# A change to a kernel

A Trainium2 kernel in raw Bass. Each change is traced through the code before it is run; then its result is given, and at the end why.

## The inputs

From the reference program:

~~~python
D_MODEL = 1024
BATCH = 1
SEQ = 256
DEPTH = 1
CHUNK = 64
N_MEM = 256
SB_HEADS = 8
SB_HEAD_DIM = 64
SB_WIDTH = SB_HEADS * SB_HEAD_DIM
SB_BLOCK = 128
CONV_CH = 256
CONV_WIDTH = 31
SSM_CH = 256
SSM_GROUP = 16
SSM_GROUPS = SSM_CH // SSM_GROUP
SSM_STATE = 64
MIX_WIDTH = SB_WIDTH + CONV_CH + SSM_CH
IN_PROJ = 3 * SB_WIDTH + 2 * CONV_CH + SSM_CH
XA_HEADS = 4
XA_HEAD_DIM = D_MODEL // XA_HEADS
XA_WIDTH = XA_HEADS * XA_HEAD_DIM
FFN_HIDDEN = ((int(math.ceil(8 * D_MODEL / 3)) + 255) // 256) * 256
EPS = 1e-6
CTX_LEN = 256
GRID_W = 64
ML_WIDTH = D_MODEL // 2
ML_HEADS = 4
ML_HEAD_DIM = ML_WIDTH // ML_HEADS
ML_CHUNK = 128
GLA_WIDTH = D_MODEL - ML_WIDTH
GLA_HEADS = 4
GLA_DV = GLA_WIDTH // GLA_HEADS
GLA_KEY_WIDTH = GLA_WIDTH // 2
GLA_DK = GLA_KEY_WIDTH // GLA_HEADS
GLA_RANK = 16
GLA_TAU = 16.0
GLA_CHUNK = 64
CONV_W = 3
MIX_WIDTH_2 = ML_WIDTH + GLA_WIDTH
P_TOTAL = sum(PROJ_WIDTHS)
PEER_HEADS = 8
PEER_NKEYS = 128
PEER_TOPK = 16
PEER_QDIM = 256
def setup_inputs(seed=0):
    out = dict(first_inputs(seed))
    for name, value in second_inputs(seed + 1).items():
        if name != "x":
            out[name + "_2"] = value
    return out
def setup_inputs(seed=0):
    import zlib
    import numpy as np
    out = dict(_drawn_inputs(seed))
    spreads = {}
    factors = {'norm_mix_g': 3.025,
     'sb_q_norm_g': 8.0,
     'sb_k_norm_g': 8.0,
     'conv_dw_b': 2.975,
     'conv_ln_g': 5.95,
     'conv_ln_b': 6.282,
     'ssm_lam_re': 8.0,
     'ssm_b_re': 2.695,
     'ssm_c_re': 2.701,
     'branch_norm_g': 3.648,
     'norm_xa_g': 8.0,
     'norm_mem_g': 8.0,
     'xa_q_norm_g': 8.0,
     'xa_k_norm_g': 8.0,
     'norm_ffn_g': 4.634,
     'ctx_2': 2.835,
     'b_mod_2': 4.27,
     'norm1_g_2': 8.0,
     'ml_norm_g_2': 200.0,
     'gla_lr_w2_2': 2.88,
     'gla_alpha_b_2': 21.824,
     'gla_norm_g_2': 41.558,
     'norm2_g_2': 64.0,
     'norm_f_g_2': 24.328,
     'c_ctx_2': 2.979,
     'ml_conv_w_2': 8.0}
    for name, (base, spread) in spreads.items():
        noise = np.random.default_rng([zlib.crc32(name.encode()), seed]).standard_normal(out[name].shape)
        drawn = base * np.exp(spread * noise) if base else spread * noise
        out[name] = jnp.asarray(drawn.astype(out[name].dtype))
    for name, factor in factors.items():
        out[name] = (out[name] * factor).astype(out[name].dtype)
    return out
~~~

## The kernel

This version passes the check below. Parts that the changes do not touch are left out, as marked.

~~~python
from contextlib import ExitStack
import concourse.bass as bass
from concourse import mybir
ALU = mybir.AluOpType
ACT = mybir.ActivationFunctionType
AX = mybir.AxisListType
F32 = mybir.dt.float32
U32 = mybir.dt.uint32
I32 = mybir.dt.int32
P = 128
D = 1024
KD = D // P
T = 256
TB = T // P
EPS = 1e-6
RING, SLOT = 6, 2048
BANKS = 4
SB_H, SB_D = 8, 64
SB_SCALE = SB_D ** -0.5
CW = 31
CLIP = 30.0
NEVER = -1e30
NS = 8
MAGIC = 12582912.0
PI_A, PI_B, PI_C = 6.28125, 0.0019350051879882812, 3.0199160505563e-07
TURN = 6.2831845
XH, XD = 4, 256
FH = 2816
FB = FH // P
MH = 4
GC = 64
NE = 128
PH, TOPK = 8, 16
COLS = {}
# ... lines 35 to 43 left out
NPAR = _at
class Products:
    def __init__(self):
        self.number, self.bank, self.takers, self.rank = {}, {}, {}, {}
        self.count, self.turn = 0, 0
        self.takes = {}
        self.in_bank = [None] * BANKS
    def add(self, key, takers, banked=True):
        assert key not in self.number, key
        self.number[key] = self.count
        self.count += 1
        self.takers[key] = takers
        before = None
# ... lines 57 to 65 left out
class Area:
    def __init__(self, ap, size):
        self.ap, self.size, self.at, self.top = ap, size, 0, 0
    def take(self, *shape, parts=P, dt=None):
        n = 1
        for s in shape:
            n *= s
        a = self.ap[0:parts, self.at:self.at + n]
        self.at += n
        assert self.at <= self.size, (self.at, self.size)
        if dt is not None:
            a = a.bitcast(dt)
        names = "abcde"[:len(shape)]
        if len(shape) > 1:
            a = a.rearrange(f"p ({' '.join(names)}) -> p {' '.join(names)}", **{n: s for n, s in zip(names, shape)})
        return a
def program(nc, d):
    plan = Products()
    items, released = [], []
    with ExitStack() as ctx:
        def sb(name, shape, dt=F32):
            t = ctx.enter_context(nc.sbuf_tensor(name, shape, dt))
            return t[tuple(slice(0, n) for n in shape)]
        def sem(name):
            return ctx.enter_context(nc.semaphore(name))
        ring = sb("ring", [P, RING, SLOT])
        x = sb("x", [P, KD, T])
        hh = sb("hh", [P, 2, KD, T])
        other, h = hh[:, 0], hh[:, 1]
        par = sb("par", [P, NPAR])
        ident = sb("ident", [P, P])
        ones = sb("ones", [P, P])
        iota = sb("iota", [P, P])
        idx = sb("idx", [P, 3, T])
        eps = sb("eps", [P, 1])
        mod = sb("mod", [P, 6, KD, 2])
        gain = sb("gain", [P, 3, KD])
        big = sb("big", [P, NE * T])
        ps = ctx.enter_context(nc.psum_tensor("ps", [P, 8, 512], F32))
        sums = ps[:, 4:8, :].rearrange("p b (h t) -> p (b h) t", t=T)
        def col(name, i=0, parts=P):
            at, n = COLS[name]
            assert i < n
            return par[0:parts, at + i:at + i + 1]
        def cols(name):
            at, n = COLS[name]
            return par[:, at:at + n]
# ... lines 113 to 198 left out
        pq = area.take(2 * PH, T)
# ... lines 200 to 208 left out
        side = area.take(2, TB, PH, TOPK, dt=U32)
        side_f = area.take(2, TB, PH, TOPK)
        hit = area.take(PH, TOPK, TOPK)
        keys3 = area.take(3, TB, PH, TOPK)
        bsum = area.take(TB, PH)
        g_all = big.rearrange("p (t e) -> p t e", e=NE)
        spare = other.rearrange("p k t -> p (k t)")
        hot = spare.rearrange("p (n s e) -> p n s e", n=8, s=2)
        std_f = spare[:, 4 * T:5 * T]
        act_e = spare[:, 0:2 * T].rearrange("p (n t) -> p n t", n=2)
        w_e = spare[:, 2 * T:4 * T].rearrange("p (n t) -> p n t", n=2)
        loaded = sem("inputs_loaded")
        in_ring = [sem(f"weights_in_slot{i}") for i in range(RING)]
        made = sem("product_made")
        drained = {"dve": sem("products_taken_by_vector"), "act": sem("products_taken_by_scalar")}
        chain = {n: sem(f"{n}_step_done") for n in ("dve", "act", "pool")}
        flags = {}
        def flag(name):
            if name not in flags:
                flags[name] = sem(name)
            return flags[name]
        def number(key):
            return plan.number[key] + 1
        class Steps:
            def __init__(self, eng, name):
                self.eng, self.name, self.n = eng, name, 0
                self.taken = 0
            def link(self, ins):
                self.n += 1
                ins.then_inc(chain[self.name], 1)
                self.eng.wait_ge(chain[self.name], self.n)
            def product(self, key):
                self.eng.wait_ge(made, number(key))
                return ps[:, plan.bank[key], :]
            def took(self, key, ins):
                self.taken += 1
                assert plan.rank[key, self.name] == self.taken, key
                ins.then_inc(drained[self.name], 1)
            def after(self, key, taker=None):
                for r in ([taker] if taker else plan.takers[key]):
                    self.eng.wait_ge(drained[r], plan.rank[key, r])
            def wait(self, name, n=1):
                self.eng.wait_ge(flag(name), n)
        block = ctx.enter_context(nc.Block())
        @block.tensor
        def _(pe):
            open_items = []
            def after(key, taker=None):
                for r in ([taker] if taker else plan.takers[key]):
                    pe.wait_ge(drained[r], plan.rank[key, r])
            def begin(key, *takers):
                before = plan.add(key, takers)
                if before is not None:
                    after(before)
                return ps[:, plan.bank[key], :]
            def weights(name, i, width=SLOT):
                n = len(items)
                items.append((name, i, width))
                released.append(None)
                open_items.append(n)
                pe.wait_ge(in_ring[n % RING], 16 * (n // RING + 1))
                return ring[:, n % RING, 0:width]
            def release():
                for n in open_items:
                    released[n] = plan.count
                open_items.clear()
            def mm(out, lhsT, rhs, start=True, stop=True):
                return nc.tensor.matmul(out, lhsT, rhs, start=start, stop=stop, skip_group_check=True)
            def project(key, takers, name, i, rhs, nk=KD, halves=2, n=T):
                bank = begin(key, *takers)
                w = weights(name, i, halves * nk * P).rearrange("p (m k c) -> p m k c", m=halves, k=nk)
                for m in range(halves):
                    for k in range(nk):
                        last = mm(bank[:, m * n:(m + 1) * n], w[:, m, k, :], rhs(k), k == 0, k == nk - 1)
                last.then_inc(made, 1)
                release()
            def total(key, parts, takers=("act",), n=T, ones_=None):
                bank = begin(key, *takers)
                for i, part in enumerate(parts):
                    last = mm(bank[:, 0:n], ones if ones_ is None else ones_, part, i == 0, i == len(parts) - 1)
                last.then_inc(made, 1)
            def tokens(key, takers, w, act, block_):
                bank = begin(key, *takers)
                for k in range(KD):
                    last = mm(bank, act[:, k, block_ * P:(block_ + 1) * P], w[k // 4][:, k % 4, :], k == 0, k == KD - 1)
                last.then_inc(made, 1)
# ... lines 295 to 304 left out
            last.then_inc(made, 1)
            pe.wait_ge(flag("h_ready"), 1)
            project("u", ("dve",), "w_in", 8, hk)
            after("b_t")
# ... lines 309 to 365 left out
            def scores(hd):
                rows = slice(64 * (hd % 2), 64 * (hd % 2) + 64)
                bank = begin(("z", hd), "dve")
                mm(bank[:, 0:T], qk[rows, 4 + hd // 2, 0:P], qk[rows, hd // 2, :])
                mm(bank[:, T:T + P], qk[rows, 4 + hd // 2, P:T], qk[rows, hd // 2, P:T]).then_inc(made, 1)
            def later(hd):
                pe.wait_ge(flag("softplus_ready"), 2 * (hd + 1))
                s = z_p[:, hd % 2, :]
                bank = begin(("later", hd), "dve")
                mm(bank[:, 0:T], lower, s[:, 0:T], True, False)
                mm(bank[:, P:T], ones, s[:, T:T + P], False, True)
                mm(bank[:, T:T + P], lower, s[:, T:T + P]).then_inc(made, 1)
            def weighted(pair):
                bank = begin(("o", pair), "act")
                for hd in (2 * pair, 2 * pair + 1):
                    pe.wait_ge(flag("sb_weights_ready"), hd + 1)
                    out = bank[64 * (hd % 2):64 * (hd % 2) + 64, :]
                    w = z_w[:, hd % 4, :]
                    vh = slice(SB_D * hd, SB_D * hd + SB_D)
                    mm(out[:, 0:T], v_sb[:, 0, vh], w[:, 0:T], True, False)
                    last = mm(out[:, P:T], v_sb[:, 1, vh], w[:, T:T + P], False, True)
                last.then_inc(made, 1)
# ... lines 388 to 428 left out
            def xa_scores(hd):
                pe.wait_ge(flag("xa_heads_ready"), hd + 1)
                bank = begin(("xs", hd), "dve", "act")
                for b in range(TB):
                    for j in range(2):
                        last = mm(bank[:, b * T:(b + 1) * T], xq[:, 2 * hd + j, b * P:(b + 1) * P], xk[:, 2 * hd + j, :],
                                  j == 0, j == 1)
                last.then_inc(made, 1)
# ... lines 437 to 476 left out
            pe.wait_ge(flag("other_ready"), 2)
            pe.wait_ge(flag("h_ready"), 4)
            def both(key, taker, w, m=P):
                bank = begin(key, taker)
                for k in range(KD):
                    last = mm(bank[0:m, :].rearrange("p (a t) -> p a t", a=2), w[:, k, :], hh[:, :, k, :], k == 0, k == KD - 1)
                last.then_inc(made, 1)
# ... lines 484 to 602 left out
            total("peer_sum", [sq[:, k, :] for k in range(KD)])
            pe.wait_ge(flag("h_ready"), 5)
            for i in range(PH):
                project(("pq", i), ("act",), "peer_wq", i, hk)
# ... lines 607 to 624 left out
            hot_ready, w_made, w_read = flag("one_hot_ready"), flag("expert_weights_made"), flag("expert_weights_read")
            def expert_weights(n, half, static):
                pe.wait_ge(hot_ready, n + 1)
                if not static:
                    pe.wait_ge(w_read, n - 1)
                for q in range(4):
                    last = mm(ps[:, half, q * NE:(q + 1) * NE], hot[:, 4 * half + q, 0, :], hot[:, 4 * half + q, 1, :])
                last.then_inc(w_made, 1)
            for half in range(2):
                expert_weights(half, half, True)
            with pe.Fori(1, T // 8) as i:
                for half in range(2):
                    expert_weights(2 * i + half, half, False)
            s_made, s_read = flag("activations_made"), flag("activations_read")
            e_ready, e_added = flag("weighted_ready"), flag("experts_added")
            pe.wait_ge(w_read, T // 4)
            def activations(c, q, n_use, static):
                slot = 2 * (q // 2)
                if q % 2 == 0:
                    pe.wait_ge(in_ring[slot], n_use(slot))
                if not (static and q < 2):
                    pe.wait_ge(s_read, c - 1)
                w = ring[:, slot, :].rearrange("p (m k e) -> p m k e", m=2, k=KD)
                for k in range(KD):
                    last = mm(ps[:, q % 2, 0:T], w[:, q % 2, k, :], h[:, k, :], k == 0, k == KD - 1)
                last.then_inc(s_made, 1)
            def add_experts(c, q, n_use, first_=False):
                slot = 2 * (q // 2) + 1
                if q % 2 == 0:
                    pe.wait_ge(in_ring[slot], n_use(slot))
                pe.wait_ge(e_ready, c + 1)
                w = ring[:, slot, (q % 2) * D:(q % 2 + 1) * D]
                for m in range(KD):
                    last = mm(sums[:, m, :], w[:, m * P:(m + 1) * P], w_e[:, q % 2, :], first_ and m % 2 == 0, False)
                last.then_inc(e_added, 1)
            before = {s_: 16 * len([n for n in range(len(items)) if n % RING == s_]) for s_ in range(4)}
            for q in range(4):
                activations(q, q, lambda s_: before[s_] + 16, True)
                if q:
                    add_experts(q - 1, q - 1, lambda s_: before[s_] + 16, q == 1)
            with pe.Fori(1, NE // 4) as i:
                use = lambda s_: 16 * i + (before[s_] + 16)
                for q in range(4):
                    activations(4 * i + q, q, use, False)
                    add_experts(4 * i + (q - 1), (q - 1) % 4, use)
            add_experts(NE - 1, 3, None)
            pe.wait_ge(flag("squares_ready"), 12)
            total("final_sum", [h[:, k, :] for k in range(KD)])
        @block.sync
        def _(sp):
            sp.dma_start(par[:, :], d["par"]).then_inc(loaded, 16)
            sp.dma_start(ssb, d["ssm_bc"]).then_inc(flag("ssm_bc_loaded"), 16)
            sp.dma_start(x[:, :, :], d["x"]).then_inc(flag("x_loaded"), 16)
            sp.dma_start(other, d["mem"]).then_inc(flag("mem_loaded"), 16)
            for n, (name, i, width) in enumerate(items):
                if (name, i) == ("xa_wo", 0):
                    sp.wait_ge(made, number(("xv", 1, 1)))
                    sp.dma_start(other, d["ctx"]).then_inc(flag("ctx_loaded"), 16)
                if n >= RING:
                    sp.wait_ge(made, released[n - RING])
                sp.dma_start(ring[:, n % RING, 0:width], d[name][i]).then_inc(in_ring[n % RING], 16)
            last_in = {s_: max(n for n in range(len(items)) if n % RING == s_) for s_ in range(4)}
            s_made, e_added = flag("activations_made"), flag("experts_added")
            def load_experts(pair, p):
                sp.dma_start(ring[:, 2 * p, :], d["peer_u"][pair]).then_inc(in_ring[2 * p], 16)
            def load_outputs(pair, p):
                sp.dma_start(ring[:, 2 * p + 1, :], d["peer_v"][pair]).then_inc(in_ring[2 * p + 1], 16)
            for p in range(2):
                sp.wait_ge(made, released[last_in[2 * p]])
                load_experts(p, p)
                sp.wait_ge(made, released[last_in[2 * p + 1]])
                load_outputs(p, p)
            with sp.Fori(1, NE // 4) as i:
                for p in range(2):
                    sp.wait_ge(s_made, 4 * i + (2 * p - 2))
                    load_experts(2 * i + p, p)
                    sp.wait_ge(e_added, 4 * i + (2 * p - 2))
                    load_outputs(2 * i + p, p)
            sp.wait_ge(flag("output_ready"), 1)
            sp.dma_start(d["out"], x).then_inc(flag("stored"), 16)
            sp.wait_ge(flag("stored"), 16)
        @block.vector
        def _(dve):
            v = nc.vector
# ... lines 709 to 712 left out
            def rounded_off(out, f, tmp):
                link(v.tensor_scalar(tmp, f, MAGIC, None, ALU.add))
                link(v.tensor_scalar(tmp, tmp, MAGIC, None, ALU.subtract))
                link(v.tensor_tensor(out, f, tmp, ALU.subtract))
            def reciprocal_std(key, n=T, at=0):
                s.after(key, "act")
                r = std[:, at, 0:n]
                link(v.reciprocal(r, r))
                return r
# ... lines 722 to 774 left out
            for k in range(KD):
                last = v.scalar_tensor_tensor(h[:, k, :], x[:, k, :], col("mix_g", k), r, ALU.mult, ALU.mult)
            last.then_inc(flag("h_ready"), 1)
            bank = s.product("u")
            s.took("u", v.tensor_copy(u.rearrange("p a t -> p (a t)"), bank))
# ... lines 780 to 811 left out
            for j in range(CW):
                for a in range(2):
# ... lines 814 to 818 left out
                    ins.then_inc(flag("taps_done"), 1)
                    dve.wait_ge(flag("taps_done"), max(1, 2 * j + a))
            for g in range(6):
                bank = s.product(("mod", g))
# ... lines 823 to 853 left out
            def logits(hd):
                bank = s.product(("z", hd))
                s.took(("z", hd), v.tensor_scalar(z_s[:, hd % 2, :], bank[:, 0:384], SB_SCALE, None, ALU.mult))
                s.after(("z", hd))
                v.tensor_scalar(z_e[:, hd % 2, :], z_s[:, hd % 2, :], CLIP, None, ALU.min).then_inc(flag("z_clipped"), 1)
            def softplus(hd):
                s.wait("z_log_ready", hd + 1)
                v.tensor_tensor(z_p[:, hd % 2, :], z_s[:, hd % 2, :], z_e[:, hd % 2, :], ALU.max)\
                    .then_inc(flag("z_max_ready"), 1)
            def exponents(hd):
                bank = s.product(("later", hd))
                if hd >= 4:
                    dve.wait_ge(made, number(("o", (hd - 4) // 2)))
                s.took(("later", hd), v.tensor_tensor(z_w[:, hd % 4, :], z_s[:, hd % 2, :], bank[:, 0:384],
                                                           ALU.subtract))
                s.after(("later", hd))
# ... lines 870 to 891 left out
            def add_to_x(key, i):
                bank = s.product((key, i))
                two = x[:, 2 * i:2 * i + 2, :].rearrange("p a t -> p (a t)")
                s.took((key, i), v.tensor_tensor(two, two, bank, ALU.add))
            for i in range(4):
                add_to_x("mix_out", i)
            def normed(key, src, dst, gain, at):
                r = reciprocal_std(key, T, at)
                for k in range(KD):
                    last = v.scalar_tensor_tensor(dst[:, k, :], src[:, k, :], col(gain, k), r, ALU.mult, ALU.mult)
                return last
# ... lines 903 to 917 left out
            def top(hd):
                bank = s.product(("xs", hd)).rearrange("p (b t) -> p b t", b=2)
                s.took(("xs", hd), v.tensor_reduce(xs[:, hd, 0:2], bank, AX.X, ALU.max))
                s.after(("xs", hd), "dve")
                v.tensor_scalar(xs[:, hd, 2:4], xs[:, hd, 0:2], -1.0 / 16, None, ALU.mult).then_inc(flag("xa_max_ready"), 1)
            def shares(hd):
                s.after(("xs", hd), "act")
                link(v.reciprocal(xs[:, hd, 6:8], xs[:, hd, 4:6]))
                for b in range(TB):
                    last = v.tensor_scalar(xp[:, hd % 2, b, :], xp[:, hd % 2, b, :], xs[:, hd, 6 + b:7 + b], None, ALU.mult)
                last.then_inc(flag("xa_probs_ready"), 1)
            def outputs(hd):
                bank = s.product(("xo", hd))
                s.took(("xo", hd), v.tensor_copy(xo[:, 2 * hd:2 * hd + 2, :].rearrange("p a t -> p (a t)"), bank))
# ... lines 932 to 939 left out
            def modulated(key, src, dst, which, at, g_, shift, done):
                r = reciprocal_std(key, T, at)
                for k in range(KD):
                    last = v.scalar_tensor_tensor(dst[:, k, :], src[:, k, :], gain[:, g_, k:k + 1], r, ALU.mult, ALU.mult)
                link(last)
                for k in range(KD):
                    last = v.tensor_scalar(dst[:, k, :], dst[:, k, :], mod[:, shift, k, which:which + 1], None, ALU.add)
                last.then_inc(flag(done), 1)
# ... lines 948 to 999 left out
            def running(dst, src, r, part, backwards, op, initial, by):
                lo, hi = part
                a, b = dst[r, lo:hi], src[r, lo:hi]
                if backwards:
                    a, b = a[:, ::-1], b[:, ::-1]
                return v.tensor_tensor_scan(a, one(r) if by is None else b, b, initial, *op)
# ... lines 1006 to 1059 left out
            def decays(hd):
                for dr in range(2):
                    bank = s.product(("row", hd, dr))
                    s.after(("row", hd, dr), "act")
                    r = 32 * dr + hd
                    for b in range(4):
                        last = v.tensor_scalar(dec[:, hd % 2, dr, b, :], bank[:, 0:T], gcol[:, b, r:r + 1], 0.0,
                                               ALU.add, ALU.min)
                    s.took(("row", hd, dr), last)
# ... lines 1069 to 1148 left out
            NONE = -3.0e38
            def top16(values, indices, src, rest):
                link(v.max(values[:, 0:8], src))
                v.max_index(indices[:, 0:8], values[:, 0:8], src)
                link(v.match_replace(rest, values[:, 0:8], src, NONE))
                link(v.max(values[:, 8:16], rest))
                return v.max_index(indices[:, 8:16], values[:, 8:16], rest)
# ... lines 1156 to 1181 left out
                link(v.tensor_reduce(bsum[:, b], w3, AX.X, ALU.add))
                link(v.reciprocal(bsum[:, b], bsum[:, b]))
                v.tensor_tensor(w3, w3, bsum[:, b].unsqueeze(2).broadcast_to([P, PH, TOPK]), ALU.mult)\
                    .then_inc(flag("picked"), 1)
            s.after(("keys3", 0), "act")
            s.after(("keys3", 1), "act")
            hot_ready, w_made = flag("one_hot_ready"), flag("expert_weights_made")
            def one_hot(t, half):
                for q in range(4):
                    at = t + q
                    k1, k2, wt = (idx[:, i, bass.ds(at, 1)] for i in range(3))
                    v.tensor_scalar(hot[:, 4 * half + q, 0, :], iota, k1, wt, ALU.is_equal, ALU.mult)
                    last = v.tensor_scalar(hot[:, 4 * half + q, 1, :], iota, k2, None, ALU.is_equal)
                last.then_inc(hot_ready, 1)
            for half in range(2):
                one_hot(4 * half, half)
            with dve.Fori(1, T // 8) as i:
                for half in range(2):
                    dve.wait_ge(w_made, 2 * i + (half - 1))
                    one_hot(8 * i + 4 * half, half)
            s_read, e_ready, e_added = flag("activations_read"), flag("weighted_ready"), flag("experts_added")
            dve.wait_ge(w_made, T // 4)
            def weighted(c, q, static):
                dve.wait_ge(s_read, c + 1)
                if not (static and q < 2):
                    dve.wait_ge(e_added, c - 1)
                v.tensor_tensor(w_e[:, q % 2, :], act_e[:, q % 2, :], g_all[:, :, bass.ds(c, 1)].rearrange("p t o -> p (t o)"),
                                ALU.mult).then_inc(e_ready, 1)
            dve.wait_ge(flag("expert_weights_read"), T // 4)
            for q in range(4):
                weighted(q, q, True)
            with dve.Fori(1, NE // 4) as i:
                for q in range(4):
                    weighted(4 * i + q, q, False)
            dve.wait_ge(e_added, NE)
            for k in range(KD):
                last = v.scalar_tensor_tensor(x[:, k, :], sums[:, k, :], mod[:, 5, k, 0:1], x[:, k, :], ALU.mult, ALU.add)
            last.then_inc(flag("x_final"), 1)
            s.after("final_sum", "act")
            r = std_f
# ... lines 1222 to 1226 left out
        def _(act):
            a_ = nc.scalar.activation
            s = Steps(act, "act")
            def squares(dst, src):
                return a_(dst, src, ACT.Square)
            def std_of(key, count, n=T, at=0):
                bank = s.product(key)
                s.took(key, a_(std[:, at, 0:n], bank[:, 0:n], ACT.Sqrt, bias=eps[:, :], scale=1.0 / count))
            def copy_out(key, dst, src=None, scale=1.0):
                bank = s.product(key)
                s.took(key, a_(dst, bank if src is None else src(bank), ACT.Copy, scale=scale))
            def halves(bank):
                return bank.rearrange("p (a t) -> p a t", a=2)
# ... lines 1240 to 1267 left out
            s.after(("qk", 3), "act")
            a_(sm[:, 21, 0:1], sm[:, 0, 0:1], ACT.Copy).then_inc(flag("squares_ready"), 1)
            s.wait("h_ready")
            for i in range(4):
                if i >= 2:
# ... lines 1273 to 1286 left out
            def log1p_exp(hd):
                s.wait("z_clipped", hd + 1)
                z = z_e[:, hd % 2, :]
                s.link(a_(z, z, ACT.Exp))
                a_(z, z, ACT.Ln, bias=1.0).then_inc(flag("z_log_ready"), 1)
            def exp_weights(hd):
                s.wait("exponents_masked", 2 * (hd + 1))
                w = z_w[:, hd % 4, :]
                a_(w, w, ACT.Exp).then_inc(flag("sb_weights_ready"), 1)
            def heads_out(pair):
                bank = s.product(("o", pair))
                a_(mixed[:, pair, :], bank[:, 0:T], ACT.Copy)
                s.took(("o", pair), squares(sq[:, pair, :], bank[:, 0:T]))
# ... lines 1300 to 1308 left out
            s.after(("o", SB_H // 2 - 1), "act")
            a_(sm[:, 21, 0:1], sm[:, 0, 0:1], ACT.Copy).then_inc(flag("branch_squares_ready"), 1)
            std_of("ssm_sum", 256, T, 0)
            std_of("conv_sum", 256, T, 1)
            s.wait("mixed_ready", 1)
            std_of("sb_sum", 512, T, 0)
            s.wait("mem_loaded", 16)
            squares(sq, other).then_inc(flag("squares_ready"), 1)
            s.wait("mixed_ready", 3)
            std_of("mem_sum", D, T, 0)
# ... lines 1319 to 1321 left out
            def heads_raw(key, i, dst):
                bank = s.product((key, i))
                a_(dst[:, 2 * i:2 * i + 2, :], halves(bank), ACT.Copy)
                s.took((key, i), squares(sq[:, 2 * i:2 * i + 2, :], halves(bank)))
            for i in range(4):
                heads_raw("xk", i, xk)
            s.after(("xk", 3), "act")
            a_(xs[:, 0, 0:1], eps[:, :], ACT.Copy).then_inc(flag("squares_ready"), 1)
            for n in range(2):
                for b in range(TB):
                    copy_out(("xv", n, b), xv[:, b, 512 * n:512 * n + 512])
            s.wait("h_ready", 2)
            for hd in range(XH):
                if hd >= 2:
# ... lines 1336 to 1339 left out
            s.after(("xq", 3), "act")
            a_(xs[:, 0, 0:1], eps[:, :], ACT.Copy).then_inc(flag("squares_ready"), 1)
            s.wait("xk_scaled", 4)
            for hd in range(XH):
# ... lines 1344 to 1346 left out
            def exps(hd):
                s.wait("xa_max_ready", hd + 1)
                if hd >= 2:
                    act.wait_ge(made, number(("xpt", hd - 2)))
                bank = s.product(("xs", hd))
                for b in range(TB):
                    last = a_(xp[:, hd % 2, b, :], bank[:, b * T:(b + 1) * T], ACT.Exp, bias=xs[:, hd, 2 + b:3 + b],
                              scale=1.0 / 16, accum_out=xs[:, hd, 4 + b:5 + b])
                s.took(("xs", hd), last)
            exps(0)
            for hd in range(XH):
                if hd + 1 < XH:
                    exps(hd + 1)
                if hd >= 2:
                    act.wait_ge(made, number(("xo", hd - 2)))
                copy_out(("xpt", hd), xpt[:, hd % 2, :, :], halves)
            s.after(("xa_out", 3), "dve")
            squares(sq, x[:, :, :]).then_inc(flag("squares_ready"), 1)
            std_of("ffn_sum", D, T, 0)
            s.wait("ctx_loaded", 16)
            squares(sq, other).then_inc(flag("squares_ready"), 1)
            std_of("ctx_sum", D, T, 1)
            for j in range(FB):
# ... lines 1370 to 1372 left out
                s.took(("ffn", j), a_(f_e[:, j % 2, :], bank[:, 0:T], ACT.Silu))
            act.wait_ge(made, number("ctx_sum"))
            s.after(("ffn_out", FB // 2 - 1), "dve")
            act.dma_start(lr_w, d["lr_w"]).then_inc(flag("lr_loaded"), 16)
# ... lines 1377 to 1414 left out
            def exps_of_decays(hd):
                for dr in range(2):
                    bank = s.product(("row", hd, dr))
                    if hd >= 2:
                        s.after(("mn", hd - 2, dr), "dve")
                    s.took(("row", hd, dr), a_(floor[:, hd % 2, dr, :], bank[:, T:], ACT.Copy))
                    s.after(("row", hd, dr), "dve")
                    e = dec[:, hd % 2, dr]
                    a_(e, e, ACT.Exp).then_inc(flag("decays_ready"), 1)
# ... lines 1424 to 1448 left out
                if i >= 2:
                    s.wait("mix2_ready", i - 1)
                std_of(("mix2_sum", i), P, 512, i % 2)
            s.after(("mix2_out", 3), "dve")
            squares(sq, x[:, :, :]).then_inc(flag("squares_ready"), 1)
            std_of("peer_sum", D, T, 0)
            for i in range(PH):
                copy_out(("pq", i), pq[:, 2 * i:2 * i + 2, :], halves)
            for b in range(TB):
                for g in range(4):
                    copy_out(("psc", b, g), psc[:, b, 4 * g:4 * g + 4, :].rearrange("p j e -> p (j e)"))
            for b in range(TB):
                s.wait("best_ready", b + 1)
# ... lines 1462 to 1465 left out
            def keep_weights(t, n, half):
                act.wait_ge(w_made, n + 1)
                a_(g_all[:, bass.ds(t, 4), :], ps[:, half, :].rearrange("p (t e) -> p t e", e=NE), ACT.Copy).then_inc(w_read, 1)
            with act.Fori(0, T // 8) as i:
                for half in range(2):
                    keep_weights(8 * i + 4 * half, 2 * i + half, half)
            s_made, s_read, e_ready = flag("activations_made"), flag("activations_read"), flag("weighted_ready")
            act.wait_ge(w_read, T // 4)
            def activate(c, q, static):
                act.wait_ge(s_made, c + 1)
                if not (static and q < 2):
                    act.wait_ge(e_ready, c - 1)
                a_(act_e[:, q % 2, :], ps[:, q % 2, 0:T], ACT.Gelu).then_inc(s_read, 1)
            for q in range(4):
                activate(q, q, True)
            with act.Fori(1, NE // 4) as i:
                for q in range(4):
                    activate(4 * i + q, q, False)
            s.wait("x_final")
            squares(h, x[:, :, :]).then_inc(flag("squares_ready"), 1)
            bank = s.product("final_sum")
            s.took("final_sum", a_(std_f, bank[:, 0:T], ACT.Sqrt, bias=eps[:, :], scale=1.0 / D))
        @block.gpsimd
        def _(pool):
# ... lines 1490 to 1513 left out
            for i in range(2):
                link(g.tensor_scalar(rot[:, i], trig[:, i], MAGIC, None, ALU.add))
                link(g.tensor_scalar(rot[:, i], rot[:, i], MAGIC, None, ALU.subtract))
                g.tensor_tensor(trig[:, i], trig[:, i], rot[:, i], ALU.subtract).then_inc(flag("turns_ready"), 1)
            def before_query(tile, name, fill=0.0):
                for at in (0, T):
                    t = tile[:, at:at + P]
                    g.affine_select(t, t, pattern=[[1, P]], compare_op=ALU.is_gt, fill=fill, base=0,
                                    channel_multiplier=-1).then_inc(flag(name), 1)
            def mask_softplus(hd):
                s.wait("z_max_ready", hd + 1)
                before_query(z_p[:, hd % 2, :], "softplus_ready")
# ... lines 1526 to 1537 left out
            def seen(t, sign, base, n, name):
                g.affine_select(t, t, pattern=[[sign, n]], compare_op=ALU.is_ge, fill=0.0, base=base,
                                channel_multiplier=-sign).then_inc(flag(name), 1)
            for hd in range(MH):
# ... lines 1542 to 1547 left out
                seen(e[:, 1, 3, :], -1, P, T, "decays_masked")
            pool.wait_ge(made, number(("mn", MH - 1, 1)))
            g.memset(att, 0.0).then_inc(flag("att_zeroed"), 1)
            s.wait("att_zeroed")
# ... lines 1552 to 1562 left out
def blocks(w):
    k, n = w.shape
    return w.reshape(k // P, P, n // 256, 2, P).transpose(2, 1, 3, 0, 4).reshape(n // 256, P, -1)
def rows(w, k):
    kk, n = w.shape
    return w.reshape(kk // (P * k), k, P, n).transpose(0, 2, 1, 3).reshape(-1, P, k * n)
def features(a):
    t, f = a.shape
    return a.T.reshape(f // P, P, t).transpose(1, 0, 2)
def lay_out(i):
# ... lines 1573 to 1576 left out
    two = lambda a: np.concatenate([a, a]).reshape(P, 1)
    def gate_bias(a, kind):
        out = np.zeros((P, 1), np.float32)
        for dr in range(2):
            out[32 * dr:32 * dr + MH, 0] = a.reshape(2, 2, MH)[dr, kind]
        return out
# ... lines 1583 to 1620 left out
        for kind in range(2):
# ... lines 1622 to 1625 left out
    for dr in range(2):
        lr[16 * dr:16 * dr + 16, dr] = i["gla_lr_w2_2"][0][dr]
    o["lr_w"] = lr
    o["w2_out"] = blocks(i["w_out_2"][0])
    o["peer_wq"] = blocks(i["peer_wq_2"][0])
    o["peer_keys"] = i["peer_keys_2"][0].reshape(2 * PH, NE, P).transpose(2, 0, 1).reshape(1, P, -1)
    o["peer_u"] = i["peer_u_2"][0].reshape(NE, NE // 2, 2, KD, P).transpose(1, 4, 2, 3, 0).reshape(NE // 2, P, -1)
    o["peer_v"] = i["peer_v_2"][0].reshape(NE, NE // 2, 2 * D).transpose(1, 0, 2)
    return {n: np.ascontiguousarray(a) for n, a in o.items()}
def kernel(**inputs):
    import numpy as _np
    import concourse.bacc as _bacc
    from concourse import mybir as _mybir
    from concourse.bass_utils import run_bass_kernel_spmd as _run
    nc = _bacc.Bacc("TRN2", target_bir_lowering=False, num_devices=1)
    arrays, d = {}, {}
    for name, a in lay_out({n: _np.asarray(a) for n, a in inputs.items()}).items():
        arrays[f"in_{name}"] = a
        d[name] = nc.dram_tensor(f"in_{name}", a.shape, _mybir.dt.from_np(a.dtype), kind="ExternalInput").ap()
    d["out"] = nc.dram_tensor("out_0", (P, KD, T), _mybir.dt.float32, kind="ExternalOutput").ap()
    program(nc, d)
    r = _run(nc, [arrays], core_ids=[0])
    return _np.ascontiguousarray(r.results[0]["out_0"].transpose(1, 0, 2).reshape(D, T).T)[None]
~~~

## The check

Each version is built for the chip and then run in the instruction-level simulator with its race detector on. The run must end, and the outputs must be finite and agree with the reference within bounds. A version can fail by a data race, a semaphore race, a deadlock, NaN or inf, wrong values, a read of memory that it has not written, or a refusal by the build. The simulator fills memory that was never written with NaN and refuses most reads of bytes that still belong to an earlier tile. The race detector takes semaphore waits and drains, with what follows from them, as order. Queue order serves between TensorE's matmuls and transposes, except in the row-tile case below; on another engine it does not order a compute instruction's write after an earlier compute instruction's read, whatever the distance. It also counts as data races, when nothing orders them, two engines on one PSUM bank and 32-partition quadrant, reads included; two matmuls from different row tiles of one tiling mode into one bank and quadrant; and two Pool instructions in which different Q7 cores both read or both write the same 16 partitions, the cores being counted from each operand's start partition. A wait on an engine's compute instruction covers its earlier compute instructions. Most reads of SBUF or PSUM bytes last written under another tensor's name are refused, padding included.

## Change 1, to the kernel above

~~~diff
--- before.py
+++ after.py
@@ -5,6 +5,7 @@
 ACT = mybir.ActivationFunctionType
 AX = mybir.AxisListType
 F32 = mybir.dt.float32
+F32R = mybir.dt.float32r
 U32 = mybir.dt.uint32
 I32 = mybir.dt.int32
 P = 128
@@ -88,19 +89,25 @@
             return t[tuple(slice(0, n) for n in shape)]
         def sem(name):
             return ctx.enter_context(nc.semaphore(name))
-        ring = sb("ring", [P, RING, SLOT])
         x = sb("x", [P, KD, T])
-        hh = sb("hh", [P, 2, KD, T])
-        other, h = hh[:, 0], hh[:, 1]
         par = sb("par", [P, NPAR])
-        ident = sb("ident", [P, P])
         ones = sb("ones", [P, P])
-        iota = sb("iota", [P, P])
-        idx = sb("idx", [P, 3, T])
         eps = sb("eps", [P, 1])
         mod = sb("mod", [P, 6, KD, 2])
         gain = sb("gain", [P, 3, KD])
         big = sb("big", [P, NE * T])
+        shapes = {"ring": [P, RING, SLOT], "hh": [P, 2, KD, T], "tables": [P, 2, P], "idx": [P, 3, T]}
+        def views(prefix, dt):
+            with ExitStack() as place:
+                handles = {n: place.enter_context(nc.sbuf_tensor(prefix + n, shape, dt)) for n, shape in shapes.items()}
+            return {n: t[tuple(slice(0, w) for w in shapes[n])] for n, t in handles.items()}
+        whole, split = views("", F32), views("split_", F32R)
+        ring = whole["ring"]
+        hh = whole["hh"]
+        other, h = hh[:, 0], hh[:, 1]
+        tables = whole["tables"]
+        ident, iota = tables[:, 0], tables[:, 1]
+        idx = whole["idx"]
         ps = ctx.enter_context(nc.psum_tensor("ps", [P, 8, 512], F32))
         sums = ps[:, 4:8, :].rearrange("p b (h t) -> p (b h) t", t=T)
         def col(name, i=0, parts=P):
@@ -212,11 +219,17 @@
         keys3 = area.take(3, TB, PH, TOPK)
         bsum = area.take(TB, PH)
         g_all = big.rearrange("p (t e) -> p t e", e=NE)
-        spare = other.rearrange("p k t -> p (k t)")
-        hot = spare.rearrange("p (n s e) -> p n s e", n=8, s=2)
-        std_f = spare[:, 4 * T:5 * T]
-        act_e = spare[:, 0:2 * T].rearrange("p (n t) -> p n t", n=2)
-        w_e = spare[:, 2 * T:4 * T].rearrange("p (n t) -> p n t", n=2)
+        half_slots = ring.rearrange("p s (n w) -> p (s n) w", n=2)
+        hot = half_slots[:, 8:10, :].rearrange("p a w -> p (a w)").rearrange("p (n s e) -> p n s e", n=8, s=2)
+        u_tile, v_tile = half_slots[:, 0:4, :], half_slots[:, 4:8, :]
+        split_slots = split["ring"].rearrange("p s (n w) -> p (s n) w", n=2)
+        u_high, v_high = split_slots[:, 8:10, :], split_slots[:, 10:12, :]
+        u_low, v_low = split_slots[:, 0:4, :], split_slots[:, 4:8, :]
+        h_high, h_low = split["hh"][:, 0], split["hh"][:, 1]
+        act_e = idx[:, 0:2, :]
+        w_low = split["idx"][:, 0:2, :]
+        w_high = [split["idx"][:, 2, :], split["tables"].rearrange("p a b -> p (a b)")]
+        std_f = idx[:, 0, :]
         loaded = sem("inputs_loaded")
         in_ring = [sem(f"weights_in_slot{i}") for i in range(RING)]
         made = sem("product_made")
@@ -229,6 +242,8 @@
             return flags[name]
         def number(key):
             return plan.number[key] + 1
+        def emptied(slot):
+            return released[max(n for n in range(len(items)) if n % RING == slot)]
         class Steps:
             def __init__(self, eng, name):
                 self.eng, self.name, self.n = eng, name, 0
@@ -637,37 +652,39 @@
                     expert_weights(2 * i + half, half, False)
             s_made, s_read = flag("activations_made"), flag("activations_read")
             e_ready, e_added = flag("weighted_ready"), flag("experts_added")
+            u_split, v_split = flag("u_split"), flag("v_split")
             pe.wait_ge(w_read, T // 4)
-            def activations(c, q, n_use, static):
-                slot = 2 * (q // 2)
-                if q % 2 == 0:
-                    pe.wait_ge(in_ring[slot], n_use(slot))
+            pe.wait_ge(flag("h_split"), 1)
+            def split_mm(out, high, low, rhs_high, rhs_low, first_, last_):
+                mm(out, high, rhs_high, first_, False)
+                mm(out, high, rhs_low, False, False)
+                return mm(out, low, rhs_high, False, last_)
+            def activations(c, q, static):
+                pe.wait_ge(u_split, c + 1)
                 if not (static and q < 2):
                     pe.wait_ge(s_read, c - 1)
-                w = ring[:, slot, :].rearrange("p (m k e) -> p m k e", m=2, k=KD)
                 for k in range(KD):
-                    last = mm(ps[:, q % 2, 0:T], w[:, q % 2, k, :], h[:, k, :], k == 0, k == KD - 1)
+                    e = slice(k * P, (k + 1) * P)
+                    last = split_mm(ps[:, q % 2, 0:T], u_high[:, q % 2, e], u_low[:, q, e], h_high[:, k, :], h_low[:, k, :],
+                                    k == 0, k == KD - 1)
                 last.then_inc(s_made, 1)
-            def add_experts(c, q, n_use, first_=False):
-                slot = 2 * (q // 2) + 1
-                if q % 2 == 0:
-                    pe.wait_ge(in_ring[slot], n_use(slot))
+            def add_experts(c, q, first_=False):
+                pe.wait_ge(v_split, c + 1)
                 pe.wait_ge(e_ready, c + 1)
-                w = ring[:, slot, (q % 2) * D:(q % 2 + 1) * D]
                 for m in range(KD):
-                    last = mm(sums[:, m, :], w[:, m * P:(m + 1) * P], w_e[:, q % 2, :], first_ and m % 2 == 0, False)
+                    e = slice(m * P, (m + 1) * P)
+                    last = split_mm(sums[:, m, :], v_high[:, q % 2, e], v_low[:, q, e], w_high[q % 2], w_low[:, q % 2, :],
+                                    first_ and m % 2 == 0, False)
                 last.then_inc(e_added, 1)
-            before = {s_: 16 * len([n for n in range(len(items)) if n % RING == s_]) for s_ in range(4)}
             for q in range(4):
-                activations(q, q, lambda s_: before[s_] + 16, True)
+                activations(q, q, True)
                 if q:
-                    add_experts(q - 1, q - 1, lambda s_: before[s_] + 16, q == 1)
+                    add_experts(q - 1, q - 1, q == 1)
             with pe.Fori(1, NE // 4) as i:
-                use = lambda s_: 16 * i + (before[s_] + 16)
                 for q in range(4):
-                    activations(4 * i + q, q, use, False)
-                    add_experts(4 * i + (q - 1), (q - 1) % 4, use)
-            add_experts(NE - 1, 3, None)
+                    activations(4 * i + q, q, False)
+                    add_experts(4 * i + (q - 1), (q - 1) % 4)
+            add_experts(NE - 1, 3)
             pe.wait_ge(flag("squares_ready"), 12)
             total("final_sum", [h[:, k, :] for k in range(KD)])
         @block.sync
@@ -683,23 +700,19 @@
                 if n >= RING:
                     sp.wait_ge(made, released[n - RING])
                 sp.dma_start(ring[:, n % RING, 0:width], d[name][i]).then_inc(in_ring[n % RING], 16)
-            last_in = {s_: max(n for n in range(len(items)) if n % RING == s_) for s_ in range(4)}
             s_made, e_added = flag("activations_made"), flag("experts_added")
-            def load_experts(pair, p):
-                sp.dma_start(ring[:, 2 * p, :], d["peer_u"][pair]).then_inc(in_ring[2 * p], 16)
-            def load_outputs(pair, p):
-                sp.dma_start(ring[:, 2 * p + 1, :], d["peer_v"][pair]).then_inc(in_ring[2 * p + 1], 16)
-            for p in range(2):
-                sp.wait_ge(made, released[last_in[2 * p]])
-                load_experts(p, p)
-                sp.wait_ge(made, released[last_in[2 * p + 1]])
-                load_outputs(p, p)
+            for q in range(4):
+                sp.wait_ge(made, emptied(q // 2))
+                sp.dma_start(u_tile[:, q, :], d["peer_u"][q]).then_inc(flag(f"u_in{q}"), 16)
+            for q in range(4):
+                sp.wait_ge(made, emptied(2 + q // 2))
+                sp.dma_start(v_tile[:, q, :], d["peer_v"][q]).then_inc(flag(f"v_in{q}"), 16)
             with sp.Fori(1, NE // 4) as i:
-                for p in range(2):
-                    sp.wait_ge(s_made, 4 * i + (2 * p - 2))
-                    load_experts(2 * i + p, p)
-                    sp.wait_ge(e_added, 4 * i + (2 * p - 2))
-                    load_outputs(2 * i + p, p)
+                for q in range(4):
+                    sp.wait_ge(s_made, 4 * i + (q - 3))
+                    sp.dma_start(u_tile[:, q, :], d["peer_u"][4 * i + q]).then_inc(flag(f"u_in{q}"), 16)
+                    sp.wait_ge(e_added, 4 * i + (q - 3))
+                    sp.dma_start(v_tile[:, q, :], d["peer_v"][4 * i + q]).then_inc(flag(f"v_in{q}"), 16)
             sp.wait_ge(flag("output_ready"), 1)
             sp.dma_start(d["out"], x).then_inc(flag("stored"), 16)
             sp.wait_ge(flag("stored"), 16)
@@ -1185,6 +1198,10 @@
                     .then_inc(flag("picked"), 1)
             s.after(("keys3", 0), "act")
             s.after(("keys3", 1), "act")
+            s.wait("h_high_ready")
+            dve.wait_ge(made, number(("pq", PH - 1)))
+            v.tensor_tensor(h_low, h, h_high.bitcast(F32), ALU.subtract).then_inc(flag("h_split"), 1)
+            dve.wait_ge(made, emptied(RING - 2))
             hot_ready, w_made = flag("one_hot_ready"), flag("expert_weights_made")
             def one_hot(t, half):
                 for q in range(4):
@@ -1200,19 +1217,36 @@
                     dve.wait_ge(w_made, 2 * i + (half - 1))
                     one_hot(8 * i + 4 * half, half)
             s_read, e_ready, e_added = flag("activations_read"), flag("weighted_ready"), flag("experts_added")
-            dve.wait_ge(w_made, T // 4)
+            def low_of(kind, c, q):
+                tile, high, low = (u_tile, u_high, u_low) if kind == "u" else (v_tile, v_high, v_low)
+                dve.wait_ge(flag(kind + "_high_ready"), c + 1)
+                v.tensor_tensor(low[:, q, :], tile[:, q, :], high[:, q % 2, :].bitcast(F32), ALU.subtract)\
+                    .then_inc(flag(kind + "_split"), 1)
             def weighted(c, q, static):
+                a, g_ = act_e[:, q % 2, :], g_all[:, :, bass.ds(c, 1)].rearrange("p t o -> p (t o)")
                 dve.wait_ge(s_read, c + 1)
                 if not (static and q < 2):
                     dve.wait_ge(e_added, c - 1)
-                v.tensor_tensor(w_e[:, q % 2, :], act_e[:, q % 2, :], g_all[:, :, bass.ds(c, 1)].rearrange("p t o -> p (t o)"),
-                                ALU.mult).then_inc(e_ready, 1)
+                v.tensor_tensor(w_high[q % 2], a, g_, ALU.mult)
+                v.tensor_tensor(a, a, g_, ALU.mult).then_inc(flag("whole_weighted"), 1)
+                dve.wait_ge(flag("whole_weighted"), c + 1)
+                v.tensor_tensor(w_low[:, q % 2, :], a, w_high[q % 2].bitcast(F32), ALU.subtract).then_inc(e_ready, 1)
+            def experts(i, static, last_=False):
+                for q in range(4):
+                    c = 4 * i + q
+                    weighted(c, q, static)
+                    if not (last_ and q >= 2):
+                        low_of("u", c + 2, (q + 2) % 4)
+                    if not (last_ and q >= 3):
+                        low_of("v", c + 1, (q + 1) % 4)
+            low_of("u", 0, 0)
+            low_of("u", 1, 1)
+            low_of("v", 0, 0)
             dve.wait_ge(flag("expert_weights_read"), T // 4)
-            for q in range(4):
-                weighted(q, q, True)
-            with dve.Fori(1, NE // 4) as i:
-                for q in range(4):
-                    weighted(4 * i + q, q, False)
+            experts(0, True)
+            with dve.Fori(1, NE // 4 - 1) as i:
+                experts(i, False)
+            experts(NE // 4 - 1, False, True)
             dve.wait_ge(e_added, NE)
             for k in range(KD):
                 last = v.scalar_tensor_tensor(x[:, k, :], sums[:, k, :], mod[:, 5, k, 0:1], x[:, k, :], ALU.mult, ALU.add)
@@ -1452,6 +1486,8 @@
             s.after(("mix2_out", 3), "dve")
             squares(sq, x[:, :, :]).then_inc(flag("squares_ready"), 1)
             std_of("peer_sum", D, T, 0)
+            s.wait("h_ready", 5)
+            a_(h_high, h[:, :, :], ACT.Copy).then_inc(flag("h_high_ready"), 1)
             for i in range(PH):
                 copy_out(("pq", i), pq[:, 2 * i:2 * i + 2, :], halves)
             for b in range(TB):
@@ -1470,17 +1506,32 @@
                 for half in range(2):
                     keep_weights(8 * i + 4 * half, 2 * i + half, half)
             s_made, s_read, e_ready = flag("activations_made"), flag("activations_read"), flag("weighted_ready")
-            act.wait_ge(w_read, T // 4)
-            def activate(c, q, static):
-                act.wait_ge(s_made, c + 1)
+            e_added = flag("experts_added")
+            act.wait_ge(w_made, T // 4)
+            def high_of(kind, i, c, q, static):
+                tile, high, used = (u_tile, u_high, s_made) if kind == "u" else (v_tile, v_high, e_added)
+                act.wait_ge(flag(f"{kind}_in{q % 4}"), 16 * i + 16 * (q // 4 + 1))
                 if not (static and q < 2):
-                    act.wait_ge(e_ready, c - 1)
-                a_(act_e[:, q % 2, :], ps[:, q % 2, 0:T], ACT.Gelu).then_inc(s_read, 1)
-            for q in range(4):
-                activate(q, q, True)
-            with act.Fori(1, NE // 4) as i:
+                    act.wait_ge(used, c - 1)
+                a_(high[:, q % 2, :], tile[:, q % 4, :], ACT.Copy).then_inc(flag(kind + "_high_ready"), 1)
+            def activate(i, static, last_=False):
                 for q in range(4):
-                    activate(4 * i + q, q, False)
+                    c = 4 * i + q
+                    act.wait_ge(s_made, c + 1)
+                    if not (static and q < 2):
+                        act.wait_ge(e_added, c - 1)
+                    a_(act_e[:, q % 2, :], ps[:, q % 2, 0:T], ACT.Gelu).then_inc(s_read, 1)
+                    if not (last_ and q >= 2):
+                        high_of("u", i, c + 2, q + 2, static)
+                    if not (last_ and q >= 3):
+                        high_of("v", i, c + 1, q + 1, static)
+            high_of("u", 0, 0, 0, True)
+            high_of("u", 0, 1, 1, True)
+            high_of("v", 0, 0, 0, True)
+            activate(0, True)
+            with act.Fori(1, NE // 4 - 1) as i:
+                activate(i, False)
+            activate(NE // 4 - 1, False, True)
             s.wait("x_final")
             squares(h, x[:, :, :]).then_inc(flag("squares_ready"), 1)
             bank = s.product("final_sum")
@@ -1629,8 +1680,8 @@
     o["w2_out"] = blocks(i["w_out_2"][0])
     o["peer_wq"] = blocks(i["peer_wq_2"][0])
     o["peer_keys"] = i["peer_keys_2"][0].reshape(2 * PH, NE, P).transpose(2, 0, 1).reshape(1, P, -1)
-    o["peer_u"] = i["peer_u_2"][0].reshape(NE, NE // 2, 2, KD, P).transpose(1, 4, 2, 3, 0).reshape(NE // 2, P, -1)
-    o["peer_v"] = i["peer_v_2"][0].reshape(NE, NE // 2, 2 * D).transpose(1, 0, 2)
+    o["peer_u"] = i["peer_u_2"][0].reshape(NE, NE, KD, P).transpose(1, 3, 2, 0).reshape(NE, P, -1)
+    o["peer_v"] = i["peer_v_2"][0].reshape(NE, NE, D).transpose(1, 0, 2)
     return {n: np.ascontiguousarray(a) for n, a in o.items()}
 def kernel(**inputs):
     import numpy as _np
~~~

### Trace

1. Hunks in order.
 - `F32R` is added.
 - Allocation: ring, hh, tables (ident and iota joined) and idx are allocated twice at the same place, once as F32 and once as F32R with the prefix `split_`.
 - Views: hot moves to ring slot 4. u_tile and u_low take slots 0-1, v_tile and v_low slots 2-3, u_high slot 4, v_high slot 5. h_high lies on other and h_low on h. act_e and w_low lie on idx[0:2], w_high on idx[2] and on tables, std_f on idx[0].
 - `emptied(slot)` is added.
 - PE: three float32r matmuls replace each fp32 one, with new waits on u_split, v_split and h_split.
 - SP: one tile per expert, with semaphores u_in0..3 and v_in0..3.
 - DVE: h_low, low_of, a three-instruction weighted, and a peeled last trip.
 - ACT: h_high, high_of, and a peeled activate.
 - lay_out: peer_u and peer_v are cut per expert.

2. Allocation. `with ExitStack() as place` closes before the second call, so the second set of handles takes the bytes that the first gave back. The sizes per partition are 48 KiB ring, 16 KiB hh, 1 KiB tables and 3 KiB idx, as before. Would a later `sb(...)` land on the freed bytes? Lines 113-198 are left out, and the printed ones after them carve from `area`. No printed line allocates SBUF after the views.

3. Layout. `peer_u` goes to (NE, NE, KD, P) and is transposed (1,3,2,0), giving tile c as [P, KD*128] = [128, 1024], half a slot. The slice `k*P:(k+1)*P` then picks the experts for feature block k. `peer_v` tile c is [expert, 1024], sliced per m. Both match the old pairs, and g_all is still indexed by c. Closed.

4. Names. Is any byte read under a name other than its last writer's? u_tile[q] is written by DMA as ring and read by ACT and DVE as ring. u_low[q] is then written as split_ring and read by PE as split_ring. The next DMA writes ring again before ACT reads. u_high is written and read as split_ring, since the bitcast keeps the tensor. h_low is written over h as split_hh after `made >= number(("pq", PH - 1))`, and h is later rewritten by `squares(h, x)` as hh before final_sum. act_e is written as idx and w_low as split_idx, then ACT rewrites idx. std_f is written as idx before its read. Closed.

5. h_high over other. ACT writes it after `s.wait("h_ready", 5)` and after the product peer_sum, which follows every PE `both` product in PE order. h_low waits h_high_ready (ACT's read of h) and the last pq. PE waits h_split. Closed.

6. hot in slot 4. `dve.wait_ge(made, emptied(RING - 2))` covers the last PE read of slot 4, which itself waited for the DMA. ACT writes u_high only after `act.wait_ge(w_made, T // 4)` = 64, when PE has finished all hot reads. v_high in slot 5 follows the same wait, which comes after every ring product. Closed.

7. SP counts. For i=1, q=0 the u wait is s_made >= 1, so expert 0 is done and u_tile[0] is free. At i=16, q=2 it is 63: expert 62 comes next in that slot's line as 4*15+2=62, whose completion makes 63. At i=31, q=3 it is 124, expert 123. The v waits use e_added in the same way. ACT's `high_of("u", i, c + 2, q + 2)` with i=0, q=2 waits u_in0 >= 32, the second load. At i=30, q=3 it waits u_in1 >= 16*30+32 = 512, the 32nd load, tile 125. All are met by the proper load.

8. High and low halves. u_high[q%2] for expert c waits s_made >= c-1, so expert c-2 has been multiplied. PE had waited u_split for it, so DVE's read of u_high is finished too. The v side does this through e_added. For the first two experts the earlier users of these bytes, hot and the ring products, are closed in step 6.

9. Deadlock? PE's activations(c) needs u_split c+1, made by DVE after weighted(c-2). That needs ACT's gelu of c-2 and e_added >= c-3, both behind earlier PE products. add_experts(c-1) needs v_split c, made in DVE's step c-2, and e_ready c. ACT's v high of c-1 needs e_added >= c-2, which is add_experts(c-3), before activations(c-1) on PE. The last trip drops u at q >= 2 and v at q = 3, as 128 experts require. No cycle.

10. activations alternate banks 0 and 1 with s_read >= c-1 before reuse. sums lie in banks 4-7, and of the add_experts calls only add_experts(0) starts them, at even m, so the odd half of each bank finds its bits clear and overwrites. The Trainium skill's PSUM page allows that for disjoint columns. Closed.

11. iota and idx overwritten. Does w_high[1] on tables or w_high[0] on idx[2] race with one_hot's reads on the same DVE? hot_ready leads to PE, w_made to ACT, and `dve.wait_ge(flag("expert_weights_read"), T // 4)` comes back, before `experts(0, True)`. ACT's gelu into act_e follows s_made, which follows PE's hot_ready waits. Ordered.

12. weighted, in itself. The waits are `s_read >= c+1` and, past the first two experts, `e_added >= c-1`. Then:
 - `v.tensor_tensor(w_high[q % 2], a, g_, ALU.mult)` reads a and writes w_high.
 - `v.tensor_tensor(a, a, g_, ALU.mult)` reads and writes a, and increments whole_weighted.
 - `dve.wait_ge(flag("whole_weighted"), c + 1)`.
 - the subtraction reads a and w_high and writes w_low over a.
 Is the second instruction's write of a ordered after the first's read of a? The first carries no increment, and no wait stands between the two lines. Both are DVE, and the check's queue order serves only TensorE: elsewhere a write after an earlier read is not ordered, whatever the distance. The wait on whole_weighted stands after the second instruction, so it orders both before the third but not the first before the second.

13. Do the extents overlap? At c=0, a is act_e[:, 0, :] = idx[:, 0, 0:256], all 128 partitions, in both instructions. Every byte coincides, and this holds for all 128 experts. The third instruction's overwrite of a is covered by whole_weighted, since a wait on an engine's compute instruction covers its earlier compute instructions. The Trainium skill's VectorE page calls the DRAIN between ops a start-to-start gap rather than a data-visibility fence, so it gives no order here either.

14. Remaining operands. ACT Copy with an F32R output and DVE subtraction with an F32R output write SBUF in 4-byte elements. The matmuls take float32r on both sides, N = 256, within one bank. No printed line shows a refusal. The high and low products leave out only low times low, so values stay close to fp32.

15. Weighing. Ring reuse, names, counts and the last trip all close. The one open pair is in weighted: DVE reads a for w_high, then overwrites a with no wait between. It is present on every schedule from expert 0, and precedes any value comparison. The forecast is a data race reported on idx at the first weighted call. The lesser risks are a float32r rule at the build and an unseen allocation.

Verdict before the run: it fails with a data race (chance of passing: 12 in 100).

### Result

The version passed the check.

## Why change 1 passed

A near version read memory that it had not written, or went out of bounds:

~~~text
RuntimeError: Attempt to read data for sbuf tensor hh (id: 14) accessed memory that's potentially conflicting with
  - split_hh (line 102, 
~~~

From that version to this one:

~~~diff
--- before.py
+++ after.py
@@ -1201,5 +1201,5 @@
             s.wait("h_high_ready")
             dve.wait_ge(made, number(("pq", PH - 1)))
-            v.tensor_tensor(h_low, h, other, ALU.subtract).then_inc(flag("h_split"), 1)
+            v.tensor_tensor(h_low, h, h_high.bitcast(F32), ALU.subtract).then_inc(flag("h_split"), 1)
             dve.wait_ge(made, emptied(RING - 2))
             hot_ready, w_made = flag("one_hot_ready"), flag("expert_weights_made")
~~~

The easiest place to break is naming. `views("", F32)` and `views("split_", F32R)` put two tensors on the same bytes, and the check refuses most reads of bytes last written under another tensor's name. ACT writes `h_high` as split_hh over the bytes that `other` names as hh.

The near version subtracted `other`. Its message refuses a read of hh that conflicts with split_hh, which fits that operand, though the printed part of the message does not name the instruction. This version reads `h_high.bitcast(F32)`, so the handle stays split_hh, while `h` is still last written as hh. `low_of` and `weighted` keep the same discipline with `high[:, q % 2, :].bitcast(F32)` and `w_high[q % 2].bitcast(F32)`.

Reuse of the bytes is held by counts. SP reloads `u_tile[:, q, :]` only after `s_made` reaches `4 * i + (q - 3)`, that is, after the tile's previous expert is multiplied; `e_added` does the same for `v_tile`.

In `weighted`, two DVE instructions read `a` and the second also overwrites it, with no wait between. The detector did not report it. The check's stated rule would call this unordered, so rule and result disagree. Nothing printed explains that. A likely reason, not run, is that the overwriting instruction reads the same bytes itself.

On a chip. No chip run of this version is shown, and a pass in the simulator leaves that open.

The trace in hindsight. Steps 12, 13 and 15 went wrong. It took `v.tensor_tensor(w_high[q % 2], a, g_, ALU.mult)` followed by `v.tensor_tensor(a, a, g_, ALU.mult)` as a certain race, from the check's sentence about a write after an earlier read on one engine. The trace assumed that the sentence covers an in-place overwriter that reads exactly the same elements; the run shows that this pair is not reported.

The printed code did show that the pair differs from a plain overwrite: the overwriting instruction itself streams the identical `a`. That made the pair a doubt, not a certainty. It did not prove the pass.

Step 13 also used the DRAIN passage wrongly. The Trainium skill's VectorE page warns there of a read after a write, whereas this is a write after a read.

Step 4 reached the kind of risk that the near version met, and closed it with the bitcast for `u_high`; neither it nor step 5 checked under which name `h_high` is read, which is where the near version failed. The counts in steps 7 to 9 hold.

To carry over. Where two tensor handles are laid over the same bytes, check for each read that its handle is the one that wrote last; a bitcast of that handle passed here, where the other handle was refused. A same-engine in-place overwrite after a read of the identical elements was not reported here, so it is weak ground for a certain race.
